# A change to a kernel

A Trainium2 kernel in raw Bass. Each change is traced through the code before it is run; then its result is given, and at the end why.

## The inputs

From the reference program:

~~~python
D_MODEL = 1024
BATCH = 1
SEQ = 4096
DEPTH = 2
N_A_LAYERS = DEPTH // 2
N_B_LAYERS = DEPTH - N_A_LAYERS
POOL_WINDOWS = (2, 4, 8, 16)
N_POOL_GROUPS = len(POOL_WINDOWS)
POOL_GROUP = D_MODEL // N_POOL_GROUPS
MAX_POOL = max(POOL_WINDOWS)
HEAD_DIM = 64
N_Q_HEADS = D_MODEL // HEAD_DIM
N_KV_HEADS = 4
Q_PER_KV = N_Q_HEADS // N_KV_HEADS
WINDOW = 128
BLOCK = 128
ROPE_THETA = 10000.0
N_GROUPS = 4
EXPERTS_PER_GROUP = 8
N_EXPERTS = N_GROUPS * EXPERTS_PER_GROUP
TOP_K_IN_GROUP = 2
D_EXPERT = 512
PLE_DIM = 256
EPS = 1e-6
kernel_name = 'yoco_pool_swa_sink_hier_moe_ple'
_drawn_inputs = setup_inputs
def setup_inputs(seed: int = 0) -> dict:
    key = jax.random.key(seed)
    ks = jax.random.split(key, 32)
    f32 = jnp.float32
    def nrm(k, shape, scale):
        return jax.random.normal(k, shape, f32) * scale
    D = D_MODEL
    QD = N_Q_HEADS * HEAD_DIM
    KD = N_KV_HEADS * HEAD_DIM
    positions = (jnp.arange(SEQ, dtype=jnp.int32)[None, :]
                 + jax.random.randint(ks[2], (BATCH, 1), 0, 1024, dtype=jnp.int32))
    return {
        'x': nrm(ks[0], (BATCH, SEQ, D), 1.0),
        'p': nrm(ks[1], (DEPTH, BATCH, SEQ, PLE_DIM), 1.0),
        'positions': positions,
        'g_mix': 1.0 + nrm(ks[3], (DEPTH, D), 0.05),
        'g_ffn': 1.0 + nrm(ks[4], (DEPTH, D), 0.05),
        'pool_w': nrm(ks[5], (N_A_LAYERS, N_POOL_GROUPS, POOL_GROUP, POOL_GROUP), POOL_GROUP ** -0.5),
        'pool_scale': 1.0 + nrm(ks[6], (N_A_LAYERS, D), 0.1),
        'g_kv': 1.0 + nrm(ks[7], (D,), 0.05),
        'w_k': nrm(ks[8], (D, KD), D ** -0.5),
        'w_v': nrm(ks[9], (D, KD), D ** -0.5),
        'w_q': nrm(ks[10], (N_B_LAYERS, D, QD), D ** -0.5),
        'w_o': nrm(ks[11], (N_B_LAYERS, QD, D), QD ** -0.5),
        'sinks': nrm(ks[12], (N_B_LAYERS, N_Q_HEADS), 0.5),
        'w_group_router': nrm(ks[13], (DEPTH, D, N_GROUPS), D ** -0.5),
        'b_group_router': nrm(ks[14], (DEPTH, N_GROUPS), 0.01),
        'w_expert_router': nrm(ks[15], (DEPTH, D, N_EXPERTS), D ** -0.5),
        'b_expert_router': nrm(ks[16], (DEPTH, N_EXPERTS), 0.01),
        'w_exp_gate': nrm(ks[17], (DEPTH, N_EXPERTS, D, D_EXPERT), D ** -0.5),
        'w_exp_up': nrm(ks[18], (DEPTH, N_EXPERTS, D, D_EXPERT), D ** -0.5),
        'w_exp_down': nrm(ks[19], (DEPTH, N_EXPERTS, D_EXPERT, D), D_EXPERT ** -0.5),
        'g_ple': 1.0 + nrm(ks[20], (DEPTH, D), 0.05),
        'w_ple_gate': nrm(ks[21], (DEPTH, D, D), D ** -0.5),
        'w_ple_up': nrm(ks[22], (DEPTH, PLE_DIM, D), 0.5 * PLE_DIM ** -0.5),
        'g_final': 1.0 + nrm(ks[23], (D,), 0.05),
    }
def setup_inputs(seed=0):
    import zlib
    import numpy as np
    out = dict(_drawn_inputs(seed))
    spreads = {}
    factors = {'g_kv': 4.008,
     'sinks': 24.594,
     'b_group_router': 3.15,
     'b_expert_router': 2.951,
     'g_ple': 5.188}
    for name, (base, spread) in spreads.items():
        noise = np.random.default_rng([zlib.crc32(name.encode()), seed]).standard_normal(out[name].shape)
        drawn = base * np.exp(spread * noise) if base else spread * noise
        out[name] = __import__('jax').numpy.asarray(drawn.astype(out[name].dtype))
    for name, factor in factors.items():
        out[name] = (out[name] * factor).astype(out[name].dtype)
    return out
~~~

## The kernel

This version passes the check below. Parts that the changes do not touch are left out, as marked.

~~~python
from contextlib import ExitStack
import numpy as np
import concourse.bass as bass
from concourse import mybir
F32 = mybir.dt.float32
BF16 = mybir.dt.bfloat16
I32 = mybir.dt.int32
U32 = mybir.dt.uint32
ALU = mybir.AluOpType
ACT = mybir.ActivationFunctionType
AX_X = mybir.AxisListType.X
P = 128
D = 1024
T = 4096
NT = T // P
KD = D // P
# ... lines 17 to 19 left out
HEAD = 64
NQ = 16
NKV = 4
KVW = NKV * HEAD
NGRP = 4
# ... lines 25 to 27 left out
F = 512
KF = F // P
PLE = 256
KPLE = PLE // P
EPS = 1e-6
NEG = -1.0e30
MAX_TILES = 2 * NT + NE
# ... lines 35 to 48 left out
def wait(eng, sem, value):
    if isinstance(value, int) and value <= 0:
        return
    eng.wait_ge(sem, value)
def done(t, u, ring=2):
    return 16 * ((t - u) // ring + 1) if isinstance(t, int) else t * (16 // ring) + (16 - 16 // ring * u)
class Mem:
# ... lines 56 to 58 left out
    def sb(self, name, shape, dt=F32):
        return self.stack.enter_context(self.nc.sbuf_tensor(f"{self.tag}_{name}", shape, dt))
    def ps(self, name, shape, dt=F32):
        return self.stack.enter_context(self.nc.psum_tensor(f"{self.tag}_ps_{name}", shape, dt))
    def sem(self, name):
        return self.nc.alloc_semaphore(f"{self.tag}_{name}")
    def sems(self, names):
        return [self.sem(n) for n in names.split()]
# ... lines 67 to 69 left out
def mm3(pe, out, lhs_hi, lhs_lo, rhs_hi, rhs_lo, first, last):
    pe.matmul(out, lhs_hi, rhs_hi, start=first, stop=False)
    pe.matmul(out, lhs_hi, rhs_lo, start=False, stop=False)
    return pe.matmul(out, lhs_lo, rhs_hi, start=False, stop=last)
# ... lines 74 to 151 left out
def pool_phase(nc, A, C):
    RING = 4
    with ExitStack() as stack:
# ... lines 155 to 169 left out
        hrow = [m.sb(f"hrow{u}", [P, 2 * D], BF16) for u in (0, 1)]
# ... lines 171 to 182 left out
        ssh_done, msh_done, rsh_done, hn_done, hi_done, lo_done, T_done, hnT_done, log_done, logits_done = m.sems(
# ... lines 184 to 187 left out
        row_t = C.hn_rows.rearrange("(t p) d -> t p d", p=P)
# ... lines 189 to 243 left out
        def _(act):
            def step(s, r):
                if has(s - 2):
                    act.wait_ge(T_done, s - 1)
                    wait(act, log_done, s - 2)
                    act.activation(hnT[:], ps_T[:], ACT.Copy).then_inc(hnT_done, 1)
                if has(s):
                    act.wait_ge(pool_done, s + 1)
                    wait(act, mix_done, s)
                    act.activation(pooled[:], ps_pool[:], ACT.Copy).then_inc(pooled_done, 1)
# ... lines 254 to 257 left out
                if has(s + 1):
# ... lines 259 to 261 left out
                    act.activation(xn[i][:, 0, :], x[i][:], ACT.Copy, scale=rsx[:, i:i + 1]).then_inc(xh_done, 1)
                if has(s - 1):
# ... lines 264 to 266 left out
                    act.activation(hrow[u][:, 0:D], hn[:], ACT.Copy).then_inc(hi_done, 1)
# ... lines 268 to 274 left out
        def _(dve):
# ... lines 276 to 282 left out
            def step(s, r):
# ... lines 284 to 292 left out
                if has(s - 2):
                    at = slice(s - 2, s - 1) if isinstance(s, int) else bass.ds(s - 2, 1)
# ... lines 295 to 297 left out
                if has(s - 1):
                    dve.wait_ge(rsh_done, s)
                    wait(dve, T_done, s - 1)
                    wait(dve, lo_done, s - 1)
                    dve.scalar_tensor_tensor(out=hn[:], in0=h1[u][:], scalar=rsh[:, 0:1], in1=g_ffn[:],
                                             op0=ALU.mult, op1=ALU.mult).then_inc(hn_done, 1)
                if has(s + 1):
                    i = (r + 1) % RING
                    dve.wait_ge(xh_done, s + 2)
                    dve.scalar_tensor_tensor(out=xn[i][:, 1, :], in0=x[i][:], scalar=rsx[:, i:i + 1], in1=xn[i][:, 0, :],
                                             op0=ALU.mult, op1=ALU.subtract).then_inc(xl_done, 1)
                if has(s - 1):
                    dve.wait_ge(hi_done, s)
                    dve.wait_ge(hn_done, s)
                    dve.tensor_tensor(hrow[u][:, D:2 * D], hn[:], hrow[u][:, 0:D], ALU.subtract).then_inc(lo_done, 1)
# ... lines 313 to 361 left out
def route_phase(nc, C, layer):
    with ExitStack() as stack:
# ... lines 364 to 369 left out
        ex = m.sb("ex", [P, NT, NGRP])
# ... lines 371 to 389 left out
        last = m.sb("last", [P, 1])
# ... lines 391 to 402 left out
        part = m.sb("part", [P, 2, MAX_TILES])
        ps_before = m.ps("before", [P, NT, NE])
# ... lines 405 to 407 left out
        s, e_in, e_out, ranked, summed, hot_done, token_done, listed, chunk_mm = m.sems(
# ... lines 409 to 411 left out
        def _(act):
            act.wait_ge(e_in, 1)
            act.activation(ex[:], ex[:], ACT.Exp).then_inc(e_out, 1)
# ... lines 415 to 436 left out
        def _(dve):
# ... lines 438 to 451 left out
            dve.tensor_tensor(ex[:], gl[:, :, 0:NGRP], gmax[:, :, 0:1].to_broadcast([P, NT, NGRP]),
                              ALU.subtract).then_inc(e_in, 1)
# ... lines 454 to 466 left out
            dve.tensor_tensor(ediff[:], emax[:, :, 1], emax[:, :, 0], ALU.subtract).then_inc(e_in, 1)
# ... lines 468 to 546 left out
            for b8 in range(2 * NT // B):
# ... lines 548 to 558 left out
                dve.sem_inc(hot_done, 1)
# ... lines 560 to 568 left out
def experts_phase(nc, A, C, layer):
    with ExitStack() as stack:
# ... lines 571 to 584 left out
        raw_loaded = [m.sem(f"raw_loaded{c}") for c in range(NCHUNK)]
        hi_done, pool_lo, dve_lo, token_done, token_seen, gathered, gather_seen, xT_turned, all_stored = m.sems(
            "hi_done pool_lo dve_lo token_done token_seen gathered gather_seen xT_turned all_stored")
        gate_mm, up_mm, silu_done, a_mul, a_done, down_mm, y_done, y_stored = m.sems(
# ... lines 589 to 593 left out
        def table(eng, kind, q, low, high):
            at = slice(q, q + 1) if isinstance(q, int) else bass.ds(q, 1)
# ... lines 596 to 609 left out
        def lo_part(eng, q, u, c, lo_done):
            eng.wait_ge(hi_done, NCHUNK * q + c + 1)
            w = slice(c * WCHUNK, (c + 1) * WCHUNK)
            eng.tensor_tensor(w_lo[u][:, w], raw[:, c, :], w_hi[u][:, w], ALU.subtract).then_inc(lo_done, 1)
        @block.sync
        def _(sp):
            def load(q, c, e):
                part, half = divmod(c, 2)
# ... lines 618 to 624 left out
            def chunk(q, u, follows, refill):
# ... lines 626 to 632 left out
                if follows:
                    sp.wait_ge(gathered, 16 * CT * (q + 1) + 16 * CT)
                    sp.sem_inc(gather_seen, 1)
                    sp.wait_ge(up_mm, KF * q + KF)
                    sp.sem_inc(gather_seen, 1)
# ... lines 638 to 653 left out
            sp.sem_inc(all_stored, 1)
        @block.scalar
        def _(act):
            act.sem_inc(down_mm, DOWN_OPEN)
            def hi_part(q, u, c):
                act.wait_ge(raw_loaded[c], 16 * q + 16)
                act.activation(w_hi[u][:, c * WCHUNK:(c + 1) * WCHUNK], raw[:, c, :], ACT.Copy).then_inc(hi_done, 1)
# ... lines 661 to 680 left out
        def _(pool):
            def gather(q):
# ... lines 683 to 685 left out
                pool.sem_inc(token_seen, 1)
# ... lines 687 to 704 left out
        def _(dve):
# ... lines 706 to 708 left out
            dve.sem_inc(y_done, Y_OPEN)
            dve.sem_inc(a_done, A_OPEN)
            dve.sem_inc(y_stored, Y_OPEN)
            def gated(q, f):
# ... lines 713 to 719 left out
                dve.tensor_tensor(aT[:, 1, f, :], a32[:], aT[:, 0, f, :], ALU.subtract).then_inc(a_done, 1)
# ... lines 721 to 736 left out
        def _(pe):
            width = pe.shape_register(0)
            def into_f(ps, u, part, f):
                out = ps[:, 0:CW].shape_from_register(width)
                for j in range(KD):
                    at = (part * KD + j) * F + f * P
                    hi, lo = (w[u][:, at:at + P] for w in (w_hi, w_lo))
# ... lines 744 to 748 left out
            def chunk(q, u, follows, refill):
# ... lines 750 to 764 left out
                with pe.Fori(0, table(pe, 3, q, 1, CT)) as j:
                    at = bass.ds(j * P, P)
# ... lines 767 to 775 left out
def split_weights(nc, C, tag, gains, jobs):
    depth = 4
    with ExitStack() as stack:
# ... lines 779 to 781 left out
        raw_loaded = [m.sem(f"raw_loaded{i}") for i in range(depth)]
        gain_loaded, gain_done, hi_done, lo_done = m.sems("gain_loaded gain_done hi_done lo_done")
        block = stack.enter_context(nc.Block())
        @block.sync
        def _(sp):
# ... lines 787 to 789 left out
            for n, (sources, _, hi, _) in enumerate(jobs):
                wait(sp, lo_done, n - depth + 1)
                for parts, rows in sources:
                    sp.dma_start(raw[n % depth][parts, 0:hi.shape[1]], rows).then_inc(raw_loaded[n % depth], 16)
# ... lines 794 to 806 left out
        def _(dve):
# ... lines 808 to 811 left out
            for n, (_, gain, hi, lo) in enumerate(jobs):
                dve.wait_ge(hi_done, n + 1)
                src = raw[n % depth][:, 0:hi.shape[1]]
                dve.scalar_tensor_tensor(out=lo, in0=src, scalar=1.0 if gain is None else gain, in1=hi,
                                         op0=ALU.mult, op1=ALU.subtract).then_inc(lo_done, 1)
def rotary_tables(nc, A, C, cos, sin):
# ... lines 818 to 826 left out
    with ExitStack() as stack:
# ... lines 828 to 831 left out
        turns = m.sb("turns", [P, NT, nf])
        loaded, step_done, ready = m.sems("loaded step_done ready")
# ... lines 834 to 864 left out
def combine_phase(nc, A, C, layer, out):
    qkv = layer == 0
    with ExitStack() as stack:
# ... lines 868 to 915 left out
        ps_p = m.ps("p", [P, 2, KPLE, P], BF16)
        ps = [m.ps(f"b{i}", [P, 512]) for i in range(5)]
        ps_gate, ps_up = (ps[0], ps[2]), (ps[1], ps[3])
        ps_q, ps_kv = (ps[4], ps[0]), ps[1]
        g_loaded = m.sem("g_loaded")
        h_ld, p_ld, y_ld, h3_st, o_st = ([m.sem(f"{n}{u}") for u in (0, 1)] for n in ("h_ld", "p_ld", "y_ld", "h3_st", "o_st"))
        slot_done, slot_seen, part_done, h2_done, ss2_done, ms2_done, rs2_done = m.sems("slot_done slot_seen part_done h2_done ss2_done ms2_done rs2_done")
        xh_done, xl_done, ph_done, pl_done, x_mm, xT_done, pT_done = m.sems("xh_done xl_done ph_done pl_done x_mm xT_done pT_done")
        gate_mm, up_mm, th_done, mid_done, h3_done = m.sems("gate_mm up_mm th_done mid_done h3_done")
        ss3_done, ms3_done, rs3_done, x3h_done, x3l_done, x3_mm, x3T_done = m.sems("ss3_done ms3_done rs3_done x3h_done x3l_done x3_mm x3T_done")
        q_mm, kv_mm, v_done, rot_mul, rot_add, o_done, q_st = m.sems("q_mm kv_mm v_done rot_mul rot_add o_done q_st")
# ... lines 927 to 930 left out
        kv_t = C.kv_rows.rearrange("(t p) d -> t p d", p=P)
# ... lines 932 to 945 left out
        def _(sp):
            if not qkv:
                sp.dma_start(g_final[:], row(A["g_final"])).then_inc(g_loaded, 16)
            def step(s, u, load, head, mid_, tail):
                if load:
# ... lines 951 to 953 left out
                    wait(sp, pl_done, t - 1)
# ... lines 955 to 958 left out
                if tail and qkv:
# ... lines 960 to 962 left out
                    sp.wait_ge(v_done, t + 1)
                    sp.dma_start(kv_t[t], kv_out[:]).then_inc(q_st, 16)
# ... lines 965 to 977 left out
        def _(pool):
            def step(s, u, load, head, mid_, tail):
                if load:
                    t = s + 2
                    wait(pool, h2_done, t - 1)
                    at = slice(t, t + 1) if isinstance(t, int) else bass.ds(t, 1)
                    pool.tensor_copy(slot[u][:], C.slot_row[:, :, at].rearrange("p c t -> p (c t)")).then_inc(slot_done, 1)
                    pool.wait_ge(slot_done, t + 1)
                    pool.sem_inc(slot_seen, 1)
# ... lines 987 to 999 left out
        def _(act):
            def step(s, u, load, head, mid_, tail):
                v = 1 - u
                if head:
# ... lines 1004 to 1006 left out
                    act.activation(ph[:, 0, :], p_in[v][:], ACT.Copy).then_inc(ph_done, 1)
# ... lines 1008 to 1011 left out
                if head:
                    t = s + 1
                    act.wait_ge(rs2_done, t + 1)
                    act.activation(x[:, 0, :], h2[v][:], ACT.Copy, scale=rs2[:, 0:1]).then_inc(xh_done, 1)
                if mid_:
# ... lines 1017 to 1024 left out
                    if qkv:
                        act.wait_ge(rs3_done, s + 1)
                        wait(act, x3_mm, s)
                        act.activation(x3[:, 0, :], h3[u][:], ACT.Copy, scale=rs3[:, 0:1]).then_inc(x3h_done, 1)
            steps(act, step)
        @block.vector
        def _(dve):
            if not qkv:
                dve.wait_ge(g_loaded, 16)
            def rotate(t, at, src, dst, heads, n, mm, mm_count, pairs):
# ... lines 1035 to 1038 left out
                w = heads * HEAD
# ... lines 1040 to 1049 left out
                for half, op in ((0, ALU.subtract), (1, ALU.add)):
                    i0, i1 = a4[:, :, half, :], b4[:, :, half, :]
                    o = dst.rearrange("p (h two f) -> p h two f", two=2, f=nf)[:, :, half, :]
                    if pairs:
# ... lines 1054 to 1056 left out
                    last = dve.tensor_tensor(o, i0, i1, op)
                last.then_inc(rot_add, 1)
            def step(s, u, load, head, mid_, tail):
                v = 1 - u
                if head:
                    t = s + 1
                    at = slice(t, t + 1) if isinstance(t, int) else bass.ds(t, 1)
                    dve.wait_ge(h_ld[v], done(t, v))
                    dve.wait_ge(y_ld[v], 2 * done(t, v))
                    dve.scalar_tensor_tensor(out=h2[v][:], in0=y0[v][:], scalar=C.gates[:, 0, at], in1=hin[v][:],
                                             op0=ALU.mult, op1=ALU.add).then_inc(part_done, 1)
                    dve.wait_ge(part_done, t + 1)
                    dve.scalar_tensor_tensor(out=h2[v][:], in0=y1[v][:], scalar=C.gates[:, 1, at], in1=h2[v][:],
                                             op0=ALU.mult, op1=ALU.add).then_inc(h2_done, 1)
                    dve.wait_ge(ph_done, t + 1)
                    dve.tensor_tensor(ph[:, 1, :], p_in[v][:], ph[:, 0, :], ALU.subtract).then_inc(pl_done, 1)
# ... lines 1073 to 1079 left out
                if tail and not qkv:
                    t = s - 1
                    dve.wait_ge(rs3_done, t + 1)
                    wait(dve, o_st[v], done(t - 2, v) if not isinstance(t, int) or t >= 2 else 0)
                    dve.scalar_tensor_tensor(out=o_out[v][:], in0=h3[v][:], scalar=rs3[:, 0:1], in1=g_final[:],
                                             op0=ALU.mult, op1=ALU.mult).then_inc(o_done, 1)
                if head:
                    t = s + 1
                    dve.wait_ge(xh_done, t + 1)
                    dve.scalar_tensor_tensor(out=x[:, 1, :], in0=h2[v][:], scalar=rs2[:, 0:1], in1=x[:, 0, :],
                                             op0=ALU.mult, op1=ALU.subtract).then_inc(xl_done, 1)
                def take_x(t):
                    dve.wait_ge(x_mm, t + 1)
                    dve.tensor_copy(pT[v][:], ps_p[:]).then_inc(pT_done, 1)
                    dve.tensor_copy(xT[v][:], ps_x[:]).then_inc(xT_done, 1)
                def residual(h):
                    c = slice(512 * h, 512 * h + 512)
# ... lines 1097 to 1106 left out
                if mid_:
                    if qkv:
                        wait(dve, h3_st[u], done(s - 2, u) if not isinstance(s, int) or s >= 2 else 0)
# ... lines 1110 to 1118 left out
                if mid_ and qkv:
                    dve.wait_ge(x3h_done, s + 1)
                    dve.scalar_tensor_tensor(out=x3[:, 1, :], in0=h3[u][:], scalar=rs3[:, 0:1], in1=x3[:, 0, :],
                                             op0=ALU.mult, op1=ALU.subtract).then_inc(x3l_done, 1)
                if tail and qkv:
                    t = s - 1
                    at = slice(t, t + 1) if isinstance(t, int) else bass.ds(t, 1)
                    wait(dve, q_st, 32 * t)
                    for h in (0, 1):
                        rotate(t, at, ps_q[h][:], q_out[:, 512 * h:512 * h + 512], 8, h, q_mm, 2 * t + h + 1, True)
                    rotate(t, at, ps_kv[:, 0:KVW], kv_out[:, 0:KVW], NKV, 2, kv_mm, t + 1, False)
                    dve.tensor_copy(kv_out[:, KVW:2 * KVW], ps_kv[:, KVW:2 * KVW]).then_inc(v_done, 1)
            steps(dve, step)
        @block.tensor
        def _(pe):
            def product(dst, lhs, w, kk, c):
                for k in range(kk):
                    mm = mm3(pe, dst, lhs[:, 0, k, :], lhs[:, 1, k, :], w[:, 0, k, c], w[:, 1, k, c], k == 0, k == kk - 1)
                return mm
            def step(s, u, load, head, mid_, tail):
                v = 1 - u
                if tail and qkv:
# ... lines 1141 to 1144 left out
                    for h in (0, 1):
                        for k in range(KD):
                            mm = pe.transpose(ps_x[:, h, k, :], x3[:, h, k * P:(k + 1) * P], C.ident_bf[:])
                    mm.then_inc(x3_mm, 1)
                def gate(h):
                    c = slice(512 * h, 512 * h + 512)
# ... lines 1151 to 1154 left out
                def up(h):
                    c = slice(512 * h, 512 * h + 512)
                    if qkv and h == 0:
                        wait(pe, rot_mul, 3 * (s - 2) + 3)
                        wait(pe, v_done, s - 1)
                    wait(pe, mid_done, 2 * s + h - 1)
                    product(ps_up[h][:], pT[u], wu, KPLE, c).then_inc(up_mm, 1)
                def turn_head():
                    t = s + 1
                    pe.wait_ge(xl_done, t + 1)
                    pe.wait_ge(pl_done, t + 1)
                    wait(pe, xT_done, t)
                    wait(pe, pT_done, t)
                    if qkv:
                        wait(pe, x3T_done, s if tail else 0)
                    for h in (0, 1):
                        for k in range(KPLE):
                            pe.transpose(ps_p[:, h, k, :], ph[:, h, k * P:(k + 1) * P], C.ident_bf[:])
                    for h in (0, 1):
                        for k in range(KD):
                            mm = pe.transpose(ps_x[:, h, k, :], x[:, h, k * P:(k + 1) * P], C.ident_bf[:])
                    mm.then_inc(x_mm, 1)
                if mid_:
                    pe.wait_ge(xT_done, s + 1)
                    pe.wait_ge(pT_done, s + 1)
# ... lines 1180 to 1190 left out
                if tail and qkv:
# ... lines 1192 to 1194 left out
                    product(ps_q[0][:], x3T, wq, KD, slice(0, 512)).then_inc(q_mm, 1)
                    if mid_:
                        pe.wait_ge(th_done, 2 * s + 1)
                    product(ps_q[1][:], x3T, wq, KD, slice(512, 1024)).then_inc(q_mm, 1)
                    if mid_:
                        pe.wait_ge(mid_done, 2 * s + 1)
                    product(ps_kv[:], x3T, wkv, KD, slice(0, 512)).then_inc(kv_mm, 1)
            steps(pe, step)
def attention_phase(nc, A, C):
    NP = NQ // 2
    HALF = NP // 2
    with ExitStack() as stack:
        m = Mem(nc, "att", stack)
        wo = m.sb("wo", [P, 2, KD, D], BF16)
        src = A["w_o"][0].rearrange("(jj s i e) n -> jj i s e n", jj=2, s=2, i=4)
        jobs = [([(slice(0, HEAD), src[c // 4, c % 4, 0]), (slice(HEAD, P), src[c // 4, c % 4, 1])], None,
                 wo[:, 0, c, :], wo[:, 1, c, :]) for c in range(NP)]
        split_weights(nc, C, "aw", [], jobs)
        g_ffn = m.sb("g_ffn", [P, D])
        w_router = m.sb("w_router", [P, KD, NLOG])
        bias = m.sb("bias", [P, NLOG])
        sink = m.sb("sink", [P, NQ])
        q_in = [m.sb(f"q_in{u}", [P, D]) for u in (0, 1)]
        kv_in = [m.sb(f"kv_in{u}", [P, 2 * KVW]) for u in (0, 1)]
# ... lines 1219 to 1230 stand in the diff
        h4 = [m.sb(f"h4_{u}", [P, D]) for u in (0, 1)]
        hn = m.sb("hn", [P, D])
        hnT = m.sb("hnT", [P, KD, P])
        hrow = [m.sb(f"hrow{u}", [P, 2 * D], BF16) for u in (0, 1)]
# ... lines 1235 to 1249 stand in the diff
        q_t = C.q_rows.rearrange("(t p) d -> t p d", p=P)
        kv_t = C.kv_rows.rearrange("(t p) d -> t p d", p=P)
        h3_t = C.h_out.rearrange("(t p) d -> t p d", p=P)
        h4_t = C.h_mid.rearrange("(t p) d -> t p d", p=P)
        row_t = C.hn_rows.rearrange("(t p) d -> t p d", p=P)
        block = stack.enter_context(nc.Block())
        def steps(eng, step):
# ... lines 1257 to 1260 left out
                step(2 * i, 0, True, True, True, True, True)
                step(2 * i + 1, 1, True, True, True, True, True)
            step(NT - 2, 0, False, True, True, True, True)
            step(NT - 1, 1, False, False, True, True, True)
            step(NT, 0, False, False, False, True, True)
# ... lines 1266 to 1271 stand in the diff
                for jj in (0, 1):
                    for k in (0, 1):
                        sp.dma_start(sink[:, 8 * jj + k:8 * jj + 8:2],
                                     row(A["sinks"][0][8 * jj + 4 * k:8 * jj + 4 * k + 4])).then_inc(loaded, 16)
            sp.dma_start(q_in[0][:], q_t[0]).then_inc(q_ld[0], 16)
# ... lines 1277 to 1282 stand in the diff
                    wait(sp, turn_mm, s + 1)
                    sp.dma_start(q_in[u][:], q_t[s + 2]).then_inc(q_ld[u], 16)
# ... lines 1285 to 1299 stand in the diff
                sp.wait_ge(row_st[u], 8 * NT)
        @block.gpsimd
        def _(pool):
            for u in (0, 1):
                pool.memset(kT[u][:], 0.0).then_inc(fixed, 1)
# ... lines 1305 to 1312 stand in the diff
                    if c == 7 and prev:
                        pool.wait_ge(ms_done, s)
                        wait(pool, hn_done, s - 1)
                        pool.tensor_tensor(rs[:], ms[:], C.minus_half[:], ALU.pow).then_inc(rs_done, 1)
                    if c < NP - 1 and cur:
                        heads(s, c + 1)
                    if c == NP - 1 and nxt:
# ... lines 1320 to 1322 left out
        def _(act):
            def exps(t, c):
                act.wait_ge(nmx_done, pairs(t, c))
                wait(act, pl_done, pairs(t, c - ER))
                for k in (0, 1):
                    n = 2 * c + k
                    e = act.activation(ex[c % ER][:, k, :], score[c][:, k, :], ACT.Exp, bias=nmx[:, n:n + 1],
                                       accum_out=esum[:, n:n + 1])
                e.then_inc(e_done, 1)
            def out_hi(t, jj):
                act.wait_ge(pv_mm, 2 * t + jj + 1)
                wait(act, wo_mm, 2 * t)
                act.activation(oT[:, 0, HALF * jj:HALF * jj + HALF, :], ps_o[:, jj, :].rearrange("p (i n) -> p i n", i=HALF),
                               ACT.Copy).then_inc(oh_done, 1)
            def step(s, u, load, nxt, cur, prev, prev2):
                v = 1 - u
                for c in range(NP):
                    if c == 0 and prev2:
# ... lines 1341 to 1360 stand in the diff
                        act.activation(junk[:], h4[v][:], ACT.Square, accum_out=ss[:]).then_inc(ss_done, 1)
                    if c == 6 and nxt:
                        act.wait_ge(turn_mm, s + 2)
                        wait(act, s_mm, NP * (s + 1))
                        act.activation(qT[:], ps_x[:], ACT.Copy).then_inc(qT_done, 1)
                    if c == 7 and cur:
                        out_hi(s, 0)
                    if c < NP - 2 and cur:
                        exps(s, c + 2)
                    if c >= NP - 2 and nxt:
                        exps(s + 1, c + 2 - NP)
            steps(act, step)
        @block.vector
        def _(dve):
            dve.wait_ge(loaded, 16 * 9)
            for c in range(NP):
                dve.tensor_copy(score[c][:, :, W:W + 1], sink[:, 2 * c:2 * c + 2].unsqueeze(2)).then_inc(top_open, 1)
            def top(t, c):
                dve.wait_ge(s_mm, pairs(t, c))
                wait(dve, e_done, pairs(t - 1, c))
                dve.sem_inc(top_open, 1)
                mask = C.mask_first if isinstance(t, int) and t == 0 else C.mask
                for k in (0, 1):
                    n = 2 * c + k
                    last = dve.tensor_tensor_reduce(out=score[c][:, k, 0:W], in0=ps_s[:, c % 2, k, :], in1=mask[:],
                                                    scale=1.0, scalar=sink[:, n:n + 1], op0=ALU.add, op1=ALU.max,
                                                    accum_out=mx[:, n:n + 1])
                last.then_inc(mx_done, 1)
                dve.wait_ge(mx_done, pairs(t, c))
                dve.tensor_scalar(nmx[:, 2 * c:2 * c + 2], mx[:, 2 * c:2 * c + 2], -1.0, None, ALU.mult).then_inc(nmx_done, 1)
            def over(t, c):
                dve.wait_ge(e_done, pairs(t, c))
                dve.reciprocal(rden[:, 2 * c:2 * c + 2], esum[:, 2 * c:2 * c + 2]).then_inc(rden_done, 1)
            def rests(t, c):
# ... lines 1395 to 1409 stand in the diff
                dve.tensor_tensor(oT[:, 1, h, :], ps_o[:, jj, :].rearrange("p (i n) -> p i n", i=HALF), oT[:, 0, h, :],
                                  ALU.subtract).then_inc(ol_done, 1)
            def residual(t, par, n):
                c = slice(512 * n, 512 * n + 512)
                dve.wait_ge(wo_mm, 2 * t + n + 1)
                dve.wait_ge(h3_ld[par], done(t, par))
                if n == 0:
                    wait(dve, h4_st[par], done(t - 2, par) if not isinstance(t, int) or t >= 2 else 0)
                dve.tensor_tensor(h4[par][:, c], ps_x[:, c], h3[par][:, c], ALU.add).then_inc(h4_done, 1)
# ... lines 1419 to 1427 stand in the diff
                    if c < NP - 1 and cur:
# ... lines 1429 to 1440 stand in the diff
                        dve.wait_ge(log_mm, s - 1)
                        at = slice(s - 2, s - 1) if isinstance(s, int) else bass.ds(s - 2, 1)
                        dve.tensor_tensor(C.logits[:, at, :].rearrange("p a b -> p (a b)"), ps_log, bias[:],
                                          ALU.add).then_inc(log_done, 1)
                    if c == 6 and nxt:
                        dve.wait_ge(turn_mm, s + 2)
                        wait(dve, s_mm, NP * (s + 1))
                        dve.wait_ge(fixed, 4)
                        for k in (0, 1):
                            rows = slice(HEAD * k, HEAD * k + HEAD)
                            last = dve.tensor_copy(kT[v][rows, :, k, :], ps_k[rows, :, :])
                        last.then_inc(kT_done, 1)
                    if c == 6 and prev:
                        dve.wait_ge(ss_done, s)
                        dve.tensor_scalar(ms[:], ss[:], 1.0 / D, EPS, ALU.mult, ALU.add).then_inc(ms_done, 1)
                    if c < NP - 2 and cur:
# ... lines 1457 to 1464 stand in the diff
                    if c == 0 and prev2:
                        dve.wait_ge(hi_done, s - 1)
                        dve.wait_ge(hn_done, s - 1)
                        dve.tensor_tensor(hrow[u][:, D:2 * D], hn[:], hrow[u][:, 0:D], ALU.subtract).then_inc(lo_done, 1)
                    if c == 7 and cur:
                        out_lo(s, 0)
                    if c == 7 and prev:
                        dve.wait_ge(rs_done, s)
                        wait(dve, hnT_mm, s - 1)
                        dve.scalar_tensor_tensor(out=hn[:], in0=h4[v][:], scalar=rs[:, 0:1], in1=g_ffn[:],
# ... lines 1475 to 1477 left out
        def _(pe):
            pe.wait_ge(loaded, 16 * 9)
            def scores(t, par, c):
                if c < 2:
                    pe.wait_ge(qT_done, t + 1)
                    pe.wait_ge(kT_done, t + 1)
                wait(pe, mx_done, pairs(t, c - 2))
                jj = c // HALF
                for b, keys in ((0, kT[1 - par]), (1, kT[par])):
# ... lines 1487 to 1513 stand in the diff
                for k in range(HALF * jj, HALF * jj + HALF):
                    mm = mm3(pe, ps_x[:, c], oT[:, 0, k, :], oT[:, 1, k, :], wo[:, 0, k, c], wo[:, 1, k, c],
                             k == 0, k == KD - 1)
                return mm
            def step(s, u, load, nxt, cur, prev, prev2):
                v = 1 - u
                for c in range(NP):
                    if c == 6 and nxt:
                        t = s + 1
                        pe.wait_ge(q_ld[v], done(t, v))
                        pe.wait_ge(kv_ld[v], done(t, v))
                        wait(pe, h4_done, 2 * s)
                        wait(pe, ol_done, 2 * s)
                        for k in range(KD):
                            pe.transpose(ps_x[:, k * P:(k + 1) * P], q_in[v][:, k * P:(k + 1) * P], C.ident[:])
                        for j in (0, 1):
                            mm = pe.transpose(ps_k[:, j, :], kv_in[v][:, j * P:(j + 1) * P], C.ident[:])
# ... lines 1531 to 1540 stand in the diff
                            pe.wait_ge(qT_done, s + 1)
                        for k in range(KD):
                            mm = pe.transpose(ps_x[:, k * P:(k + 1) * P], hn[:, k * P:(k + 1) * P], C.ident[:])
                        mm.then_inc(hnT_mm, 1)
                    if c == 1 and prev:
                        if prev2:
                            pe.wait_ge(hnT_done, s - 1)
                        if cur:
                            pe.wait_ge(qT_done, s + 1)
# ... lines 1550 to 1555 stand in the diff
                        project(c - 3, 1).then_inc(wo_mm, 1)
                    if c == 5 and prev2:
                        pe.wait_ge(hnT_done, s - 1)
                        if prev:
                            pe.wait_ge(ol_done, 2 * s - 1)
# ... lines 1561 to 1568 stand in the diff
                    if c >= NP - 2 and nxt:
                        scores(s + 1, v, c + 2 - NP)
            steps(pe, step)
class Shared:
    def __init__(self, nc, stack):
        m = Mem(nc, "all", stack)
        self.ident = m.sb("ident", [P, P])
        self.ident_bf = m.sb("ident_bf", [P, P], BF16)
        self.before = m.sb("before", [P, P])
# ... lines 1578 to 1599 left out
        self.kv_rows = dram("kv_rows", [T, 2 * KVW])
def build(nc, A, out, phases=None):
    with ExitStack() as stack:
        C = Shared(nc, stack)
# ... lines 1604 to 1607 left out
        for n, phase in enumerate(todo):
# ... lines 1609 to 1625 left out
~~~

## The check

Each version is built for the chip and then run in the instruction-level simulator with its race detector on. The run must end, and the outputs must be finite and agree with the reference within bounds. A version can fail by a data race, a semaphore race, a deadlock, NaN or inf, wrong values, a read of memory that it has not written, or a refusal by the build. The simulator fills memory that was never written with NaN and refuses most reads of bytes that still belong to an earlier tile.

## Change 1, to the kernel above

~~~diff
--- before.py
+++ after.py
@@ -1219,12 +1219,12 @@
         h3 = [m.sb(f"h3_{u}", [P, D]) for u in (0, 1)]
         qT = m.sb("qT", [P, NP, P])
         kT = [m.sb(f"kT{u}", [P, 2, 2, P]) for u in (0, 1)]
-        vp = [m.sb(f"v{u}", [P, 2, NKV, P], BF16) for u in (0, 1)]
+        vp = [m.sb(f"v{u}", [P, 2, NKV, HEAD], BF16) for u in (0, 1)]
         W = 2 * P
         score = [m.sb(f"score{c}", [P, 2, W + 1]) for c in range(NP)]
         ER = 4
         ex = [m.sb(f"ex{i}", [P, 2, W + 1]) for i in range(ER)]
-        pr = [m.sb(f"pr{i}", [P, 2, 2, W], BF16) for i in (0, 1)]
+        pr = [m.sb(f"pr{i}", [P, 2, 2, W], BF16) for i in range(ER)]
         prT = [m.sb(f"prT{jj}", [P, 8, HALF, P], BF16) for jj in (0, 1)]
         mx, nmx, esum, rden = (m.sb(n, [P, NQ]) for n in ("mx", "nmx", "esum", "rden"))
         oT = m.sb("oT", [P, 2, KD, P], BF16)
@@ -1235,15 +1235,15 @@
         junk = m.sb("junk", [P, D])
         ss, ms, rs = (m.sb(n, [P, 1]) for n in ("ss", "ms", "rs"))
         ps_s = m.ps("s", [P, 2, 2, W])
-        ps_p = m.ps("p", [P, 2, 8, P], BF16)
         ps_o = m.ps("o", [P, 2, 512])
         ps_x = m.ps("x", [P, D])
         ps_log, ps_k = ps_o[:, 0, 0:NLOG], ps_o[:, 1, 0:2 * P].rearrange("p (j n) -> p j n", j=2)
         loaded, fixed = m.sems("loaded fixed")
         q_ld, kv_ld, h3_ld, h4_st, row_st = ([m.sem(f"{n}{u}") for u in (0, 1)] for n in ("q_ld", "kv_ld", "h3_ld", "h4_st", "row_st"))
         turn_mm, qT_done, kT_done, vh_done, v_done = m.sems("turn_mm qT_done kT_done vh_done v_done")
-        s_mm, top_open, mx_done, nmx_done, e_done, rden_done, ph_done, pl_done, pT_mm, pT_done = m.sems(
-            "s_mm top_open mx_done nmx_done e_done rden_done ph_done pl_done pT_mm pT_done")
+        s_mm, top_open, mx_done, nmx_done, e_done, rden_done, ph_done, pl_done, turn_open = m.sems(
+            "s_mm top_open mx_done nmx_done e_done rden_done ph_done pl_done turn_open")
+        pT_turned = [m.sem(f"pT_turned{i}") for i in range(ER)]
         pv_mm, oh_done, ol_done, wo_mm, h4_done = m.sems("pv_mm oh_done ol_done wo_mm h4_done")
         ss_done, ms_done, rs_done, hn_done, hi_done, lo_done, hnT_mm, hnT_done, log_mm, log_done = m.sems(
             "ss_done ms_done rs_done hn_done hi_done lo_done hnT_mm hnT_done log_mm log_done")
@@ -1266,6 +1266,8 @@
             step(NT + 1, 1, False, False, False, False, True)
         def pairs(t, c):
             return NP * t + c + 1
+        def turns(t, c):
+            return 16 * (NP // ER * t + c // ER + 1)
         @block.sync
         def _(sp):
             with nc.allow_non_contiguous_dma(reason="sinks in head-pair order, once"):
@@ -1277,6 +1279,15 @@
             sp.dma_start(kv_in[0][:], kv_t[0]).then_inc(kv_ld[0], 16)
             sp.dma_start(g_ffn[:], row(A["g_ffn"][1])).then_inc(loaded, 16)
             load_router(nc, sp, A, w_router, bias, 1, loaded)
+            def turn(t, c):
+                jj, i = divmod(c, HALF)
+                sp.wait_ge(pl_done, pairs(t, c))
+                sp.sem_inc(turn_open, 1)
+                if i == 0 and not (isinstance(t, int) and t == 0):
+                    sp.wait_ge(pv_mm, 2 * (t - 1) + jj + 1)
+                    sp.sem_inc(turn_open, 1)
+                sp.dma_start(prT[jj][:, :, i, :], pr[c % ER][:].rearrange("p a k n -> p (a k n)"),
+                             transpose=True).then_inc(pT_turned[c % ER], 16)
             def step(s, u, load, nxt, cur, prev, prev2):
                 v = 1 - u
                 if load:
@@ -1285,15 +1296,18 @@
                 if cur:
                     wait(sp, h4_done, 2 * (s - 1))
                     sp.dma_start(h3[u][:], h3_t[s]).then_inc(h3_ld[u], 16)
-                if prev2:
-                    sp.wait_ge(lo_done, s - 1)
-                    sp.dma_start(row_t[s - 2], hrow[u][:]).then_inc(row_st[u], 16)
-                if load:
-                    wait(sp, v_done, s + 1)
-                    sp.dma_start(kv_in[u][:], kv_t[s + 2]).then_inc(kv_ld[u], 16)
-                if prev:
-                    sp.wait_ge(h4_done, 2 * s)
-                    sp.dma_start(h4_t[s - 1], h4[v][:]).then_inc(h4_st[v], 16)
+                for c in range(NP):
+                    if cur:
+                        turn(s, c)
+                    if c == 1 and prev2:
+                        sp.wait_ge(lo_done, s - 1)
+                        sp.dma_start(row_t[s - 2], hrow[u][:]).then_inc(row_st[u], 16)
+                    if c == 3 and load:
+                        wait(sp, v_done, s + 1)
+                        sp.dma_start(kv_in[u][:], kv_t[s + 2]).then_inc(kv_ld[u], 16)
+                    if c == 6 and prev:
+                        sp.wait_ge(h4_done, 2 * s)
+                        sp.dma_start(h4_t[s - 1], h4[v][:]).then_inc(h4_st[v], 16)
             steps(sp, step)
             for u in (0, 1):
                 sp.wait_ge(h4_st[u], 8 * NT)
@@ -1305,8 +1319,8 @@
                 pool.memset(vp[u][:], 0.0).then_inc(fixed, 1)
             def heads(t, c):
                 pool.wait_ge(rden_done, pairs(t, c))
-                wait(pool, pT_mm, pairs(t, c - 2))
-                pool.tensor_tensor(pr[c % 2][:, 0, :, :], ex[c % ER][:, :, 0:W],
+                wait(pool, pT_turned[c % ER], turns(t, c - ER))
+                pool.tensor_tensor(pr[c % ER][:, 0, :, :], ex[c % ER][:, :, 0:W],
                                    rden[:, 2 * c:2 * c + 2].unsqueeze(2).to_broadcast([P, 2, W]), ALU.mult).then_inc(ph_done, 1)
             def step(s, u, load, nxt, cur, prev, prev2):
                 for c in range(NP):
@@ -1341,20 +1355,18 @@
                         act.wait_ge(hn_done, s - 1)
                         wait(act, row_st[u], done(s - 4, u) if not isinstance(s, int) or s >= 4 else 0)
                         act.activation(hrow[u][:, 0:D], hn[:], ACT.Copy).then_inc(hi_done, 1)
-                    if c == 1 and prev2:
+                    if c == 0 and prev2:
                         act.wait_ge(hnT_mm, s - 1)
                         wait(act, log_mm, s - 2)
                         act.activation(hnT[:], ps_x[:], ACT.Copy).then_inc(hnT_done, 1)
-                    if c == 1 and prev:
+                    if c == 2 and prev:
                         out_hi(s - 1, 1)
                     if c == 1 and cur:
                         act.wait_ge(kv_ld[u], done(s, u))
                         wait(act, pv_mm, 2 * s)
                         act.wait_ge(fixed, 4)
-                        vin = kv_in[u][:, KVW:2 * KVW].rearrange("p (j k e) -> p j k e", k=2, e=HEAD)
-                        for k in (0, 1):
-                            last = act.activation(vp[u][:, 0, k:NKV:2, k * HEAD:k * HEAD + HEAD], vin[:, :, k, :], ACT.Copy)
-                        last.then_inc(vh_done, 1)
+                        vin = kv_in[u][:, KVW:2 * KVW].rearrange("p (j e) -> p j e", e=HEAD)
+                        act.activation(vp[u][:, 0, :, :], vin, ACT.Copy).then_inc(vh_done, 1)
                     if c == 6 and prev:
                         act.wait_ge(h4_done, 2 * s)
                         wait(act, ss_done, s - 1)
@@ -1395,15 +1407,9 @@
                 dve.wait_ge(ph_done, pairs(t, c))
                 for k in (0, 1):
                     n = 2 * c + k
-                    last = dve.scalar_tensor_tensor(out=pr[c % 2][:, 1, k, :], in0=ex[c % ER][:, k, 0:W], scalar=rden[:, n:n + 1],
-                                                    in1=pr[c % 2][:, 0, k, :], op0=ALU.mult, op1=ALU.subtract)
+                    last = dve.scalar_tensor_tensor(out=pr[c % ER][:, 1, k, :], in0=ex[c % ER][:, k, 0:W], scalar=rden[:, n:n + 1],
+                                                    in1=pr[c % ER][:, 0, k, :], op0=ALU.mult, op1=ALU.subtract)
                 last.then_inc(pl_done, 1)
-            def turned(t, c):
-                jj, i = divmod(c, HALF)
-                dve.wait_ge(pT_mm, pairs(t, c))
-                if i == 0:
-                    wait(dve, pv_mm, 2 * (t - 1) + jj + 1)
-                dve.tensor_copy(prT[jj][:, :, i, :], ps_p[:, c % 2, :, :]).then_inc(pT_done, 1)
             def out_lo(t, jj):
                 dve.wait_ge(oh_done, 2 * t + jj + 1)
                 h = slice(HALF * jj, HALF * jj + HALF)
@@ -1419,9 +1425,7 @@
             def step(s, u, load, nxt, cur, prev, prev2):
                 v = 1 - u
                 for c in range(NP):
-                    if c > 0 and cur:
-                        turned(s, c - 1)
-                    if c == 1 and prev:
+                    if c == 3 and prev:
                         out_lo(s - 1, 1)
                     if cur:
                         rests(s, c)
@@ -1429,12 +1433,8 @@
                         over(s, c + 1)
                     if c == 2 and cur:
                         dve.wait_ge(vh_done, s + 1)
-                        vin = kv_in[u][:, KVW:2 * KVW].rearrange("p (j k e) -> p j k e", k=2, e=HEAD)
-                        for k in (0, 1):
-                            at = (slice(k, NKV, 2), slice(k * HEAD, k * HEAD + HEAD))
-                            last = dve.tensor_tensor(vp[u][:, 1, at[0], at[1]], vin[:, :, k, :], vp[u][:, 0, at[0], at[1]],
-                                                     ALU.subtract)
-                        last.then_inc(v_done, 1)
+                        vin = kv_in[u][:, KVW:2 * KVW].rearrange("p (j e) -> p j e", e=HEAD)
+                        dve.tensor_tensor(vp[u][:, 1, :, :], vin, vp[u][:, 0, :, :], ALU.subtract).then_inc(v_done, 1)
                     if c in (4, 5) and prev:
                         residual(s - 1, v, c - 4)
                     if c == 6 and prev2:
@@ -1457,8 +1457,6 @@
                         top(s, c + 2)
                     if c == 7 and nxt:
                         top(s + 1, 0)
-                    if c == 7 and cur:
-                        turned(s, 7)
                     if c == 7 and nxt:
                         top(s + 1, 1)
                         over(s + 1, 0)
@@ -1487,27 +1485,18 @@
                     mm = pe.matmul(ps_s[:, c % 2, :, b * P:(b + 1) * P], qT[:, c, :], keys[:, jj, :, :],
                                    start=True, stop=True)
                 mm.then_inc(s_mm, 1)
-            def turn(t, c):
-                pe.wait_ge(pl_done, pairs(t, c))
-                wait(pe, pT_done, pairs(t, c - 2))
-                for part in (0, 1):
-                    for k in (0, 1):
-                        for b in (0, 1):
-                            mm = pe.transpose(ps_p[:, c % 2, 4 * part + 2 * k + b, :], pr[c % 2][:, part, k, b * P:(b + 1) * P],
-                                              C.ident_bf[:])
-                mm.then_inc(pT_mm, 1)
             def weigh(t, par, jj):
-                pe.wait_ge(pT_done, pairs(t, HALF * jj + HALF - 1))
+                for i in range(HALF):
+                    pe.wait_ge(pT_turned[i], turns(t, HALF * jj + i))
                 pe.wait_ge(v_done, t + 1)
                 wait(pe, ol_done, 2 * (t - 1) + jj + 1)
-                out = ps_o[:, jj, :].rearrange("p (i n) -> p i n", i=HALF)
-                n = 0
-                for k in (0, 1):
-                    for b, val in ((0, vp[1 - par]), (1, vp[par])):
-                        hi, lo = (prT[jj][:, 4 * part + 2 * k + b, :, :] for part in (0, 1))
-                        v_hi, v_lo = (val[:, part, 2 * jj + k, :] for part in (0, 1))
-                        mm = mm3(pe, out, v_hi, v_lo, hi, lo, n == 0, n == 3)
-                        n += 1
+                products = [(b, val, v_part, p_part) for b, val in ((0, vp[1 - par]), (1, vp[par]))
+                            for v_part, p_part in ((0, 0), (0, 1), (1, 0))]
+                for n, (b, val, v_part, p_part) in enumerate(products):
+                    for k in (0, 1):
+                        out = ps_o[HEAD * k:HEAD * k + HEAD, jj, :].rearrange("p (i n) -> p i n", i=HALF)
+                        mm = pe.matmul(out, val[:, v_part, 2 * jj + k, :], prT[jj][:, 4 * p_part + 2 * k + b, :, :],
+                                       start=n == 0, stop=n == len(products) - 1)
                 mm.then_inc(pv_mm, 1)
             def project(n, jj):
                 c = slice(512 * n, 512 * n + 512)
@@ -1531,10 +1520,6 @@
                         mm.then_inc(turn_mm, 1)
                     if c < NP - 2 and cur:
                         scores(s, u, c + 2)
-                    if c == 0 and prev:
-                        if cur:
-                            pe.wait_ge(kT_done, s + 1)
-                        weigh(s - 1, v, 1)
                     if c == 0 and prev2:
                         pe.wait_ge(hn_done, s - 1)
                         if cur:
@@ -1550,6 +1535,9 @@
                         pe.wait_ge(ol_done, 2 * s - 1)
                         project(0, 0)
                     if c == 2 and prev:
+                        if cur:
+                            pe.wait_ge(kT_done, s + 1)
+                        weigh(s - 1, v, 1)
                         project(1, 0)
                     if c in (3, 4) and prev:
                         pe.wait_ge(ol_done, 2 * s)
@@ -1561,8 +1549,6 @@
                         for k in range(KD):
                             mm = pe.matmul(ps_log, hnT[:, k, :], w_router[:, k, :], start=k == 0, stop=k == KD - 1)
                         mm.then_inc(log_mm, 1)
-                    if cur:
-                        turn(s, c)
                     if c == 6 and cur:
                         wait(pe, log_done, s - 1)
                         weigh(s, u, 0)
~~~

### Trace

1. The hunks, in order.
- Buffers: `vp` shrinks to `[P, 2, NKV, HEAD]`; `pr` goes from 2 to `ER`=4 slots.
- PSUM and semaphores: `ps_p` (2 banks), `pT_mm` and `pT_done` go; `turn_open` and four `pT_turned` arrive.
- `turns(t, c)` is added.
- SP gains `turn`, a transposing DMA `pr[c % ER]` to `prT[jj][:, :, i, :]`. Row store, kv load and h4 store move to c = 1, 3, 6.
- Pool: `heads` waits on `pT_turned[c % ER]`.
- ACT: the hnT copy moves to c = 0, `out_hi(s-1, 1)` to c = 2; V is copied in one instruction.
- DVE: `turned` goes, `out_lo(s-1, 1)` moves to c = 3, and V's low part is one subtract.
- PE: `turn` goes, `weigh` writes two 64-partition halves, and `weigh(s-1, v, 1)` moves to c = 2.

2. Space. `vp` saves 2 x 1024 B per partition and `pr` adds 2 x 2048 B: net 2 KiB. The printed large attention buffers come to about 150,000 B, against roughly 208 KiB usable. Shared buffers are left out, so no full total forms. PSUM falls from 8 banks to 6 (`ps_s` 2, `ps_o` 2, `ps_x` 2). Nothing printed points to a shortage.

3. Counting in `turns`: 16*(2t + c//4 + 1). For t=0, c=0..3 it is 16; for c=4..7, 32. For `heads(0, c<4)`, c-4 is negative, c//4 = -1, value 0, so `wait` skips. For `heads(0, 4)`: 16, turn (0,0). For `heads(5, 0)`: 16*(10-1+1)=160, ten turns on slot 0, i.e. two in each of tiles 0..4. Last: `heads(31, 7)` waits for 16*63 on slot 3, which is turn (31,3). All agree.
Can two DMAs in flight share one semaphore? Turn (t,c+4) waits `pl_done`, whose `rests` waits `ph_done`, whose `heads` waited for turn (t,c)'s full 16. One transfer per semaphore at a time, as the Trainium skill's DMA page demands for a count to mean landed data.

4. Is the transpose legal and its layout right? Input is `[128, 1024]` bf16, the flat column 512a+256k+n. Cut into 128-column blocks, block index is 4a+2k+b; the destination is `[128, 8, 128]`, SBUF. `weigh` reads `4 * p_part + 2 * k + b`: the same index. The dtype is 2-byte, the partitions a multiple of 16, the issuer SP, the destination starts multiples of 256 B apart within each `prT`. The skill's DMA page asks for those. All of this phase's printed transposing DMAs are issued by SP, one stream, so the two-stream corruption does not arise. The builder's acceptance of a 3-D destination is not printed; the forecast does not rest on a refusal.

5. Does the DMA read finished data and write free space? `pr[:, 0]` is Pool's, `pr[:, 1]` DVE's; `pl_done` follows `ph_done`. For prT, at i=0 SP waits `pv_mm >= 2 * (t - 1) + jj + 1`, so the previous tile's weigh of the same half is over. Slices i=1..3 are issued by SP after that wait. At t=0 nothing earlier read prT. PE reads after `pT_turned[i] >= turns(t, HALF*jj+i)` for all four i: 16(2t+1) or 16(2t+2). Closed by that loop.

6. The value product. Rows 64k..64k+63 of `ps_o[:, jj]` receive V head 2jj+k. Formerly V was zero padded to the same rows. The three terms (0,0), (0,1), (1,0) are hi·hi, hi·lo for p, lo·hi, as `mm3` gave. Operands: stationary `[128, 64]`, moving `[128, 4, 128]` = 512 columns, one bank; contraction 128. Do the two interleaved groups in one bank spoil each other's start bits? k=0 covers quadrants 0-1, k=1 quadrants 2-3; the skill's PSUM page gives the zero region as bank x written quadrants, independent. The start is n=0 for each k, stop n=5 for each. The column tile starts at 0 or 64, both legal. `pv_mm` sits on the last matmul; matmuls complete in order.
V's fill: head order `(j e)` equals the old 2j+k. The memset covers the new full buffer, and ACT's `fixed >= 4`, then `vh_done`, `v_done`, order it before PE, including `vp[1]` at tile 0.

7. The moved weigh and PSUM. In step s, PE at c=2 waits `kT_done >= s+1` before overwriting `ps_k`'s bank 1, and `ol_done >= 2s-2` for the previous `out_lo(s-2,1)`. `ps_k` is next written at c=6 after `ol_done >= 2s`, which is `out_lo(s-1,1)`. In bank 0, `ps_log` is written at c=5 after `ol_done >= 2s-1`, and `weigh(s,0)` waits `log_done >= s-1`. ACT reads before DVE through `oh_done`. No bank conflict.

8. Does ACT's c=1 wait `pv_mm >= 2s` now deadlock, PE issuing that weigh at c=2? Before it PE runs `scores(s,4)`, needing `mx_done` for (s,2): DVE's `top(s,2)` at c=0. That needs `scores(s,2)` and earlier exps only. PE's `project(0,0)` needs `hnT_done >= s-1`, which ACT gives at c=0, ahead of the wait. `rests(s,0)` needs heads (s,0), hence turn (s-1,4), which needs `pv_mm >= 2(s-2)+2`, already given in step s-1. DVE at c=2 waits `vh_done`, ACT's c=1; PE's weigh does not need DVE's c=2. The weigh's own `pT_turned` needs turn (s-1,7), whose `pl_done` is from DVE c=7 of step s-1. No cycle.

9. Later in the step: ACT c=2 gives `oh_done` 2s, DVE c=3 gives `ol_done` 2s, PE c=3 projects half 1 after `scores(s,5)` (`top(s,3)`, DVE c=1), DVE c=4, 5 take `wo_mm`. PE c=6 weighs half 0 after turns (s,0..3); none of these waits on PE c=6. SP: row store at c=1 needs `lo_done` from DVE c=0; kv load at c=3 needs DVE c=2; h4 store at c=6 needs residuals of c=4, 5; turn (s,4) needs `pv_mm` 2s. All come from earlier work. DVE c=7: `over(s+1,0)` needs `exps(s+1,0)`, at ACT c=6, fed by `top(s+1,0)` just before it. Closed.

10. Ends and reuse. With cur false at s=32, no turn is issued; `weigh(31, 1, 1)` waits for 16*64 per slot, exactly the 64 turns made. The kv overwrite waits `v_done`, and SP passed `turn_mm >= s+1` at the step's start. For hnT at c=0, `log_mm >= s-2` guards it and PE's `hnT_mm` follows `qT_done >= s+1`. The h4 and row stores keep their `h4_st`, `row_st` guards. The lines at the loop's start (1257 to 1260) are left out; step -1 would load kv tile 1 at c=3 without a turn.

11. Weighing: no fault found. The riskiest new access is the transposing DMA into `prT`, closed by `sp.wait_ge(pv_mm, ...)` against the earlier readers and by the four `pT_turned` waits before the matmuls. Remaining doubt lies in the builder's treatment of the 3-D transpose destination and the column-tiled matmul. The forecast is a pass.

Verdict before the run: it passes the check (chance of passing: 80 in 100).

### Result

The version passed the check. It also gave the right result on a Trainium2 chip.

## Why change 1 passed

A near version failed with a semaphore race:

~~~text
SemaphoreRace: Pool (I-8023) waits for semaphore $125 att_pT_turned >= 16, which can be met by SP (I-7699) (incremented it to 16) and also by SP (I-7708) (incremented it to 64): on hardware the wait may pass after either.
~~~

From that version to this one:

~~~diff
--- before.py
+++ after.py
@@ -1242,6 +1242,7 @@
         q_ld, kv_ld, h3_ld, h4_st, row_st = ([m.sem(f"{n}{u}") for u in (0, 1)] for n in ("q_ld", "kv_ld", "h3_ld", "h4_st", "row_st"))
         turn_mm, qT_done, kT_done, vh_done, v_done = m.sems("turn_mm qT_done kT_done vh_done v_done")
-        s_mm, top_open, mx_done, nmx_done, e_done, rden_done, ph_done, pl_done, pT_turned, turn_open = m.sems(
-            "s_mm top_open mx_done nmx_done e_done rden_done ph_done pl_done pT_turned turn_open")
+        s_mm, top_open, mx_done, nmx_done, e_done, rden_done, ph_done, pl_done, turn_open = m.sems(
+            "s_mm top_open mx_done nmx_done e_done rden_done ph_done pl_done turn_open")
+        pT_turned = [m.sem(f"pT_turned{i}") for i in range(ER)]
         pv_mm, oh_done, ol_done, wo_mm, h4_done = m.sems("pv_mm oh_done ol_done wo_mm h4_done")
         ss_done, ms_done, rs_done, hn_done, hi_done, lo_done, hnT_mm, hnT_done, log_mm, log_done = m.sems(
@@ -1266,4 +1267,6 @@
         def pairs(t, c):
             return NP * t + c + 1
+        def turns(t, c):
+            return 16 * (NP // ER * t + c // ER + 1)
         @block.sync
         def _(sp):
@@ -1280,9 +1283,10 @@
                 jj, i = divmod(c, HALF)
                 sp.wait_ge(pl_done, pairs(t, c))
-                if i == 0:
-                    wait(sp, pv_mm, 2 * (t - 1) + jj + 1)
                 sp.sem_inc(turn_open, 1)
+                if i == 0 and not (isinstance(t, int) and t == 0):
+                    sp.wait_ge(pv_mm, 2 * (t - 1) + jj + 1)
+                    sp.sem_inc(turn_open, 1)
                 sp.dma_start(prT[jj][:, :, i, :], pr[c % ER][:].rearrange("p a k n -> p (a k n)"),
-                             transpose=True).then_inc(pT_turned, 16)
+                             transpose=True).then_inc(pT_turned[c % ER], 16)
             def step(s, u, load, nxt, cur, prev, prev2):
                 v = 1 - u
@@ -1316,5 +1320,5 @@
             def heads(t, c):
                 pool.wait_ge(rden_done, pairs(t, c))
-                wait(pool, pT_turned, 16 * pairs(t, c - ER))
+                wait(pool, pT_turned[c % ER], turns(t, c - ER))
                 pool.tensor_tensor(pr[c % ER][:, 0, :, :], ex[c % ER][:, :, 0:W],
                                    rden[:, 2 * c:2 * c + 2].unsqueeze(2).to_broadcast([P, 2, W]), ALU.mult).then_inc(ph_done, 1)
@@ -1483,5 +1487,6 @@
                 mm.then_inc(s_mm, 1)
             def weigh(t, par, jj):
-                pe.wait_ge(pT_turned, 16 * pairs(t, HALF * jj + HALF - 1))
+                for i in range(HALF):
+                    pe.wait_ge(pT_turned[i], turns(t, HALF * jj + i))
                 pe.wait_ge(v_done, t + 1)
                 wait(pe, ol_done, 2 * (t - 1) + jj + 1)
~~~

The version holds because each of the four `pr` slots counts its transposing DMAs on its own semaphore, and a slot's next transfer cannot start before the last one's full count was seen. In `heads`, `wait(pool, pT_turned[c % ER], turns(t, c - ER))` precedes the write to `pr[c % ER][:, 0, :, :]`; `ph_done`, then `pl_done`, carry that order to the next `turn` on the slot. For tile 0 and c=4, Pool waits for 16 on slot 0, which only turn (0,0) can supply.

The near version put every transfer on one `pT_turned`, with `wait(pool, pT_turned, 16 * pairs(t, c - ER))`. For (0,4) that is also 16, but up to four transfers may be under way. The message names SP I-7699, which raised the count to 16, and SP I-7708, which raised it to 64, as able to meet the wait: likely turns (0,0) and (0,3). The refusal is the message's. The Trainium skill's DMA page gives the reason: completion is not first-in first-out, and a wait that counts only some of the transfers in flight on one semaphore can be met by the increments of the others. Pool could then overwrite `pr[0]` while it is still being read; no chip run of the near version is shown.

`weigh` follows the same split with four waits, `pT_turned[i]` for each `i`, in place of one total.

The trace in hindsight. Step 3 decided it: one transfer per semaphore at a time, with 16 for (0,4), 160 for (5,0) and 16*63 for (31,7), all of which recount correctly. Step 5 adds the four waits before `weigh`, and step 10's 16*64 per slot agrees with two turns per tile over 32 tiles. The result settles the doubts left in step 4 and the last step: the build took the 3-D transpose destination and the matmul into 64-partition halves, and the chip run gave the right result. Step 10 leaned on the left-out lines for step -1, and step 2's space sum was partial; the pass covers both. The trace did not discuss what the second `turn_open` increment is for, and no printed message shows that either.

To carry over. When a kernel moves a ring of buffers onto DMAs, check that transfers which can be in flight together count on separate semaphores wherever a wait counts only some of them, and that a slot's next transfer is ordered behind a wait for the full count of its previous one.
